# A change to a kernel

A Trainium2 kernel in raw Bass. Each change is traced through the code before it is run; then its result is given, and at the end why.

## The inputs

From the reference program:

~~~python
D_MODEL = 1024
BATCH = 1
SEQ = 256
DEPTH = 2
N_A_LAYERS = DEPTH // 2
N_B_LAYERS = DEPTH - N_A_LAYERS
QB = 128
DA_HEAD_DIM = 64
DA_HEADS = D_MODEL // (2 * DA_HEAD_DIM)
DA_QK = DA_HEADS * 2 * DA_HEAD_DIM
DA_V = DA_HEADS * 2 * DA_HEAD_DIM
DA_IN = 2 * DA_QK + DA_V + DA_V
LAMBDA_INIT = tuple(0.8 - 0.6 * math.exp(-0.3 * l) for l in range(N_A_LAYERS))
SB_HEAD_DIM = 64
SB_HEADS = D_MODEL // SB_HEAD_DIM
SB_W = SB_HEADS * SB_HEAD_DIM
SB_IN = SB_W + SB_W
ROPE_THETA = 500000.0
ROT_DIM = DA_HEAD_DIM // 4
RMS_EPS = 1e-6
N_AB_LAYERS = (DEPTH + 1) // 2
N_C_LAYERS = DEPTH // 2
M_HEADS = 4
M_QK_DIM = 64
M_V_DIM = 128
M_CHUNK = 64
GATE_SOFTCAP = 15.0
G_HEADS = 4
G_K_DIM = 128
G_V_DIM = 128
G_CHUNK = 64
SHORT_CONV = 4
C_HEADS = 8
C_K_DIM = D_MODEL // C_HEADS
C_V_DIM = D_MODEL // C_HEADS
C_CHUNK = 32
D_FF = 2816
FFN_CONV = 3
EPS = 1e-6
M_QK = M_HEADS * M_QK_DIM
M_V = M_HEADS * M_V_DIM
G_QK = G_HEADS * G_K_DIM
G_V = G_HEADS * G_V_DIM
def setup_inputs(seed=0):
    out = dict(first_inputs(seed))
    for name, value in second_inputs(seed + 1).items():
        if name != "x":
            out[name + "_2"] = value
    return out
def setup_inputs(seed=0):
    import zlib
    import numpy as np
    out = dict(_drawn_inputs(seed))
    spreads = {}
    factors = {'a_q_norm': 3.567,
     'a_k_norm': 3.083,
     'a_lk2': 8.0,
     'a_subln': 2.781,
     'kv_norm': 4.094,
     'b_norm': 3.904,
     'norm_gains_2': 3.275,
     'ab_m_norm_2': 8.0,
     'ab_g_a_log_2': 8.0,
     'ab_g_dt_bias_2': 3.098,
     'ab_g_norm_2': 8.0,
     'c_lb_logits_2': 8.0,
     'c_norm_2': 8.0,
     'ffn_conv_b_2': 8.0}
    for name, (base, spread) in spreads.items():
        noise = np.random.default_rng([zlib.crc32(name.encode()), seed]).standard_normal(out[name].shape)
        drawn = base * np.exp(spread * noise) if base else spread * noise
        out[name] = __import__('jax').numpy.asarray(drawn.astype(out[name].dtype))
    for name, factor in factors.items():
        out[name] = (out[name] * factor).astype(out[name].dtype)
    return out
~~~

## The kernel

This version passes the check below. Parts that the changes do not touch are left out, as marked.

~~~python
# ... lines 1 to 3 stand in the diff
from concourse import mybir
F32 = mybir.dt.float32
F32R = mybir.dt.float32r
I32 = mybir.dt.int32
ALU = mybir.AluOpType
ACT = mybir.ActivationFunctionType
AX = mybir.AxisListType
P = 128
D = 1024
S = 256
ST = S // P
KT = D // P
NC = 512
EPS = 1e-6
DA_HEADS, DA_DIM = 8, 64
SB_HEADS, SB_DIM = 16, 64
M_HEADS, G_HEADS, C_HEADS = 4, 4, 8
D_FF = 2816
FT = D_FF // P
LAMBDA_INIT = 0.8 - 0.6 * math.exp(-0.3 * 0)
ROPE_THETA, ROT = 500000.0, 16
LEVELS = [1, 2, 4, 8, 16, 32, 64]
NEG = -1.0e30
PK = 2
PIECE = PK * NC
RAW, SPLIT, AHEAD = 6, 3, 2
SCR = 13312
AB_MQK, AB_MV, AB_MO, AB_MG, AB_GQKV, AB_GG, AB_GAB = 0, 512, 1024, 1536, 1544, 3080, 3592
ROW = {}
def _rows():
# ... lines 34 to 41 left out
    for l in range(2):
        for i, name in enumerate(("tap0", "tap1", "tap2", "bias")):
            ROW[f"{name}_{l}"] = (2 + 2 * l + i // 2) * P + (i % 2) * 2 * FT
_rows()
ROW_COUNTS = [105, 48, 88, 88, 88, 88]
# ... lines 47 to 59 stand in the diff
    def put(name, value):
        at, n = CONST[name]
        t[:, at:at + n] = value
    put("ident", r == c)
    put("upper", r <= c)
    put("after", r > c)
# ... lines 66 to 75 left out
    half = ROT // 2
# ... lines 77 to 92 left out
        self.queue, self.done, self.value = queue, nc.alloc_semaphore(f"{name}_done"), {}
# ... lines 94 to 96 left out
    def mark(self, *step):
        self.count += 1
        if step:
            self.value[step] = self.count
        return 1
    def also(self, *step):
        self.value[step] = self.count
    def wait_ge(self, other, *step):
        value = other.value.get(step, 1)
        if self.met.get(other.done.name, 0) < value:
            self.met[other.done.name] = value
            self.q.wait_ge(other.done, value)
def build(nc, a, out, table):
# ... lines 110 to 113 left out
    sp = Engine(nc, nc.sync, "sp")
# ... lines 115 to 119 left out
    x_res = sb("x_res", ST, D)
    normed = sb("normed", ST, D)
# ... lines 122 to 124 left out
    scr = sb("scr", SCR)
    def over_scr(name, at, *shape):
        return nc.alloc_sbuf_tensor_at(name, [P, *shape], F32R, offset=scr_at + 4 * at)
    u_t = (sb("u_hi", KT, S, dt=F32R), over_scr("u_lo", SCR - 2048, KT, S))
    u2_t = (sb("u2_hi", KT, S, dt=F32R), over_scr("u2_lo", SCR - 4096, KT, S))
# ... lines 130 to 132 left out
    const = sb("const", N_CONST)
# ... lines 134 to 139 left out
    psum = nc.alloc_psum_tensor("psum", [P, 8, NC], F32)
    def c_(name, lo=0, hi=None):
        at, n = CONST[name]
        return const[:, at + lo:at + (n if hi is None else hi)]
# ... lines 144 to 146 left out
    def view(buf, at, *dims):
        n = 1
        for d in dims:
            n *= d
        v = buf[:, at:at + n]
        if len(dims) == 1:
            return v
        names = "abcd"[:len(dims)]
        return v.rearrange(f"p ({' '.join(names)}) -> p {' '.join(names)}",
                           **{m: d for m, d in zip(names[1:], dims[1:])})
# ... lines 157 to 169 left out
    ident = c_("ident")
    in_const, in_rows, in_gain, in_first = (nc.alloc_semaphore(n) for n in ("in_const", "in_rows", "in_gain",
                                                                           "in_first"))
    in_x = [nc.alloc_semaphore(f"in_x{t}") for t in range(ST)]
# ... lines 174 to 186 left out
    def down_piece(l, j):
        return [[(lambda r: r[:, 0:D], a["ffn_w_down_2"][l, j * P:(j + 1) * P, :])]]
# ... lines 189 to 191 left out
            order += up_pieces(l, j) + down_piece(l, j - 1)
        return order + down_piece(l, FT - 1)
# ... lines 194 to 201 stand in the diff
    plan += chunk_pieces(a["ab_w_out_2"][0, :, :], 0, 2) + ffn_pieces(0)
    plan += chunk_pieces(wc, D, 2) + chunk_pieces(wc, 0, 2) + chunk_pieces(wc, 2 * D, 4)
    plan += chunk_pieces(a["c_w_out_2"][0, :, :], 0, 2) + ffn_pieces(1)
# ... lines 205 to 209 left out
    def act_hi():
        i = act.turn
        act.turn += 1
        if i >= len(plan):
            return
        act.q.wait_ge(arrived[i % RAW], landed[i])
        if i >= SPLIT:
            act.wait_ge(pe, "used", i - SPLIT)
        act.q.activation(w_hi[i % SPLIT][:, :], raw[i % RAW][:, :], ACT.Copy).then_inc(act.done, act.mark("hi", i))
    def dve_lo():
        i = dve.turn
        dve.turn += 1
        if i >= len(plan):
            return
        dve.wait_ge(act, "hi", i)
        dve.q.tensor_tensor(w_lo[i % SPLIT][:, :], raw[i % RAW][:, :], w_hi[i % SPLIT][:, :].bitcast(F32),
                            ALU.subtract).then_inc(dve.done, dve.mark("lo", i))
    def pe_take():
        i = pe.turn
        pe.turn += 1
        pe.wait_ge(dve, "lo", i)
        return i, i % SPLIT
    def mm(o, lhs, rhs, start=True, stop=True, loose=False):
        kw = {"skip_group_check": True} if loose else {}
        return pe.q.matmul(o, lhs, rhs, start=start, stop=stop, **kw)
# ... lines 235 to 239 left out
    def tr(o, src, n=P):
        return pe.q.transpose(o, src, ident[0:n, 0:n])
    def pe_quarter(name, c, i, kind, src_t, u, pair, free=()):
        banks = [2 * pair, 2 * pair + 1]
        n, s = pe_take()
        hi, lo = (view(w[s], 0, PK, NC) for w in (w_hi, w_lo))
        pe.wait_ge(dve, u, "lo", i)
        if i == 0:
            for step in free:
                pe.wait_ge(*step)
        for b in range(2):
            for kk in range(PK):
                k = i * PK + kk
                if kind == "tokens":
                    last = mm3(psum[:, banks[b], :], [v[:, k, b * P:(b + 1) * P] for v in src_t],
                               (hi[:, kk, :], lo[:, kk, :]), k == 0, k == KT - 1)
                else:
                    for f in (2 * b, 2 * b + 1):
                        fs = slice(f * P, (f + 1) * P)
                        last = mm3(psum[:, banks[b], (f % 2) * S:(f % 2 + 1) * S], (hi[:, kk, fs], lo[:, kk, fs]),
                                   [v[:, k, :] for v in src_t], k == 0 and f % 2 == 0, k == KT - 1)
            if b == 1:
                last.then_inc(pe.done, pe.mark("used", n))
            elif i == KT // PK - 1:
                last.then_inc(pe.done, pe.mark("half0", name, c))
        if i == KT // PK - 1:
            pe.also("half1", name, c)
# ... lines 267 to 278 stand in the diff
                         scale=scale).then_inc(act.done, act.mark("ev", name, c))
    def dve_feature_half(name, c, dst, pair, scale=1.0):
        dve.wait_ge(pe, "half1", name, c)
        dve.q.tensor_scalar(dst[:, 2:4, :], psum[:, 2 * pair + 1, :].rearrange("p (f t) -> p f t", f=2), scale, None,
                            ALU.mult).then_inc(dve.done, dve.mark("ev", name, c))
    def evicted(name, c):
        return [(act, "ev", name, c), (dve, "ev", name, c)]
    eps1, eps64 = tiny(1), tiny(1)
    def act_rstd(sums, n, dst, *step, eps=eps1):
        act.wait_ge(pool, "eps")
        act.q.activation(dst, sums, ACT.Ln, scale=1.0 / n, bias=eps).then_inc(act.done, act.mark("ln", *step))
        act.wait_ge(act, "ln", *step)
        act.q.activation(dst, dst, ACT.Exp, scale=-0.5).then_inc(act.done, act.mark("rstd", *step))
    norm_sums = {n: [tiny(1) for _ in range(ST)] for n in ("na", "nb", "n00", "n02", "n10", "n12")}
    norm_rstd = {n: [tiny(1) for _ in range(ST)] for n in norm_sums}
    def act_norm(name, dsts, x_ready):
        sums, rstd = norm_sums[name], norm_rstd[name]
        act.q.preload_act_table_set("natural_log_exp_and_others")
        for t in range(ST):
            if x_ready is None:
                act.q.wait_ge(in_x[t], 16)
            else:
                act.wait_ge(dve, *x_ready, t)
            act.q.activation(normed[:, t, :], x_res[:, t, :], ACT.Square, accum_out=sums[t]).then_inc(
                act.done, act.mark("square", name, t))
            act.wait_ge(act, "square", name, t)
            act_rstd(sums[t], D, rstd[t], name, t)
        act.wait_ge(act, "rstd", name, 1)
        for c in range(2):
            cs = slice(c * NC, (c + 1) * NC)
            act.q.activation(normed[:, 1, cs], x_res[:, 1, cs], ACT.Copy, scale=rstd[1]).then_inc(
                act.done, act.mark("normed1", name, c))
        act_features(name, dsts)
    def dve_norm(name, dsts):
        rstd = norm_rstd[name]
        dve.wait_ge(act, "rstd", name, 0)
        for c in range(2):
            cs = slice(c * NC, (c + 1) * NC)
            dve.q.tensor_scalar(normed[:, 0, cs], x_res[:, 0, cs], rstd[0], None, ALU.mult).then_inc(
                dve.done, dve.mark("normed0", name, c))
# ... lines 319 to 324 stand in the diff
            pe.wait_ge(*step)
        for j in range(2):
            for t in range(ST):
# ... lines 328 to 335 stand in the diff
                                        scale=gain(2 * kk + j) if gain else 1.0)
        last.then_inc(act.done, act.mark("hi", name, kk))
    def dve_feature(name, kk, dsts):
        dve.wait_ge(act, "hi", name, kk)
        for (hi, lo), gain in dsts:
            for j in range(2):
                k, x = 2 * kk + j, psum[:, 4 + kk, j * S:(j + 1) * S]
                if gain:
                    last = dve.q.scalar_tensor_tensor(lo[:, k, :], x, gain(k), hi[:, k, :].bitcast(F32), ALU.mult,
                                                      ALU.subtract)
                else:
                    last = dve.q.tensor_tensor(lo[:, k, :], x, hi[:, k, :].bitcast(F32), ALU.subtract)
        last.then_inc(dve.done, dve.mark(name, "lo", kk))
    def pe_features(name, src, ready, free):
        for kk in range(KT // 2):
            pe_feature(name, src, kk, ready(kk) + free(kk))
    def act_features(name, dsts):
        for kk in range(KT // 2):
            act_feature(name, kk, dsts)
    def dve_features(name, dsts):
        for kk in range(KT // 2):
            dve_feature(name, kk, dsts)
    def features_read(name):
        return lambda kk: [(dve, name, "lo", kk)]
    head_sums = {"M": tiny(ST, 4), "G": tiny(ST, 4), "C": tiny(ST, 8)}
    head_rstd = {"M": tiny(ST, 4), "G": tiny(ST, 4), "C": tiny(ST, 8)}
    def act_head_norm(name, o, sq, ready):
        act.q.preload_act_table_set("natural_log_exp_and_others")
        for step in ready:
            act.wait_ge(*step)
        for t in range(ST):
            act.q.activation(sq[:, t], o[:, t], ACT.Square).then_inc(act.done, act.mark("square", name, t))
        act.wait_ge(dve, "sums", name, 1)
        act_rstd(head_sums[name], P, head_rstd[name], name)
    def dve_head_norm(name, dst, o, gates, heads, sq, ready):
        sums, rstd = head_sums[name], head_rstd[name]
        for step in ready:
# ... lines 373 to 377 left out
            dve.q.tensor_reduce(sums[:, t, :], sq[:, t], AX.X, ALU.add).then_inc(dve.done, dve.mark("sums", name, t))
# ... lines 379 to 387 left out
        for _ in range(8):
            act_hi()
    def dve_add(name, c):
        for t in range(ST):
            dst = x_res[:, t, c * NC:(c + 1) * NC]
            dve.wait_ge(pe, f"half{t}", name, c)
            dve.q.tensor_tensor(dst, psum[:, 2 * c + t, :], dst, ALU.add).then_inc(
                dve.done, dve.mark(name, "x", t) if c else dve.mark(name, "x0", t))
# ... lines 396 to 403 left out
        for step in ready:
# ... lines 405 to 409 left out
        for step in ready:
# ... lines 411 to 419 left out
        for step in ready:
# ... lines 421 to 432 left out
    rows = [view(scr, i * P, P) for i in range(6)]
    def as_rows(src):
        return src.rearrange("(r c) -> r c", c=P)
# ... lines 436 to 465 left out
        for i, src in enumerate((a["ab_m_gate_bias_2"][0, 0, :], a["ab_m_gate_bias_2"][0, 1, :],
                                 a["ab_g_dt_bias_2"][0, :], a["ab_g_a_log_2"][0, :])):
            found.append((gate_col[0:4, i:i + 1], src.rearrange("(n a) -> n a", a=1)))
        return found
    row_loads, gain_loads = row_fetches(), gain_fetches()
    rows_in, gains_in = 16 * len(row_loads), 16 * len(gain_loads)
    def gain_of(name):
        return lambda k: col(name, k)
# ... lines 474 to 498 stand in the diff
        pool.q.memset(eps1, EPS)
        pool.q.memset(eps64, DA_DIM * EPS).then_inc(pool.done, pool.mark("eps"))
        for t in range(ST):
            pool.q.wait_ge(in_x[t], 16)
# ... lines 503 to 511 stand in the diff
            for dst, src in piece:
                sp.q.dma_start(dst(raw[i % RAW]), src).then_inc(arrived[i % RAW], 16)
        sp.wait_ge(dve, "f1", "x", 0)
        sp.wait_ge(dve, "f1", "x", 1)
        sp.q.dma_start(out.rearrange("b (t p) n -> p (b t) n", p=P), x_res[:, :, :]).then_inc(out_written, 16)
        sp.q.wait_ge(out_written, 16)
# ... lines 518 to 529 left out
    lam_p, lam_s, lam_e, neg_lam, sub_gain = tiny(2, DA_DIM), tiny(2), tiny(2), tiny(1), tiny(1)
# ... lines 531 to 540 left out
    def a_chunk(c):
        return proj[:, :, A_COLS[c] * NC:(A_COLS[c] + 1) * NC]
# ... lines 543 to 552 left out
    def pe_a_quarter(n):
        c = 3 + n // 4
        pe_quarter("A", c, n % 4, "tokens", u_t, "na", 0, a_evicted(c - 1))
    def act_a_quarter(n):
        act_hi()
# ... lines 558 to 573 stand in the diff
        if c < 2:
            pe.wait_ge(dve, "cols", 5)
        elif c == 2:
            for step in evicted("A", 1):
# ... lines 578 to 583 left out
        last.then_inc(pe.done, pe.mark("A.turned", c))
    def act_a_square(c):
        for step in evicted("A", c):
# ... lines 587 to 589 left out
        act.q.activation(qk_sq[c % 2], a_chunk(c), ACT.Square).then_inc(act.done, act.mark("A.qk_sq", c))
# ... lines 591 to 596 left out
    def act_a_turned(c):
        act.wait_ge(pe, "A.turned", c)
        act.q.activation(a_feat(c)[:, :, 0:P], b4(A_TURN_BANK[c]), ACT.Copy, scale=qk_col[:, c % 2:c % 2 + 1]).then_inc(
            act.done, act.mark("A.qkT", c))
    def dve_a_turned(c):
        dve.wait_ge(pe, "A.turned", c)
# ... lines 603 to 608 left out
    def dve_a_rope(c):
        x = a_groups(c)
        if c % 2:
            dve.wait_ge(act, "rstd", "A.qk", c)
# ... lines 613 to 653 left out
        for step in evicted("A", 4 + h // 4):
# ... lines 655 to 668 left out
    def act_a_probs(h):
# ... lines 670 to 673 left out
        for t in range(ST):
            for c in range(2):
                g = 2 * (h % 4) + c
                last = act.q.activation(probs[z][:, c, tile_cols[t]], sc[:, c, tile_cols[t]], ACT.Exp,
                                        bias=peak[z][:, t, c:c + 1], scale=qk_rstd[:, 2 * (h // 4), t, g:g + 1],
                                        accum_out=denom[z][:, t, c:c + 1])
# ... lines 680 to 706 left out
    def dve_a_out(h):
        dve.wait_ge(pe, "A.value", h)
        dve.q.tensor_tensor(ao_tok[:, :, h * P:(h + 1) * P], bo[:, 0:S].rearrange("p (t n) -> p t n", t=ST),
                            inv[:, h, :, 0].unsqueeze(2).broadcast_to([P, ST, P]), ALU.mult).then_inc(
            dve.done, dve.mark("A.out", h))
    def pair_cols(e):
        return slice(e * S, (e + 1) * S)
    def act_a_pair_square(e):
        act.wait_ge(dve, "A.out", 2 * e + 1)
        if e >= 2:
            act.wait_ge(dve, "A.ao_sum", e - 2)
        act.q.activation(head_sq[e % 2], ao_tok[:, :, pair_cols(e)], ACT.Square).then_inc(
            act.done, act.mark("A.ao_sq", e))
    def act_a_pair_rstd(e):
        act.wait_ge(dve, "A.ao_sum", e)
        act_rstd(ao_sum[:, e], P, ao_rstd[:, e], "A.ao", e)
    def dve_a_pair_sum(e):
        dve.wait_ge(act, "A.ao_sq", e)
        dve.q.tensor_reduce(ao_sum[:, e], head_sq[e % 2].rearrange("p t (h n) -> p t h n", n=P), AX.X,
                            ALU.add).then_inc(dve.done, dve.mark("A.ao_sum", e))
    def dve_a_pair_gate(e):
        for step in a_evicted(6 + e // 2):
            dve.wait_ge(*step)
        dve.wait_ge(dve, "A.out", 2 * e + 1)
        dve.q.tensor_tensor(normed[:, :, pair_cols(e)], ao_tok[:, :, pair_cols(e)], a_gate[:, :, pair_cols(e)],
                            ALU.mult).then_inc(dve.done, dve.mark("A.gated", e))
    def dve_a_pair_norm(e):
        dve.wait_ge(act, "rstd", "A.ao", e)
        dve.wait_ge(dve, "A.gated", e)
        y = normed[:, :, pair_cols(e)].rearrange("p t (h n) -> p t h n", n=P)
        dve.q.tensor_tensor(y, y, ao_rstd[:, e].unsqueeze(3).broadcast_to([P, ST, 2, P]), ALU.mult).then_inc(
            dve.done, dve.mark("A.heads", e))
# ... lines 739 to 745 stand in the diff
        pe_quarter("Ao", c, i, "tokens", u2_t, "ya", c, free)
# ... lines 747 to 753 stand in the diff
            if i >= 4:
                pe.wait_ge(dve, "cols", i - 4)
            tr(psum[:, 4 + i % 4, 0:n], rows[i][0:n, :], n).then_inc(pe.done, pe.mark("cols", i))
        for i in range(4):
            pe_quarter("A", 2, i, "tokens", u_t, "na", 0, A_BEFORE[2])
# ... lines 759 to 762 left out
        for step in range(DA_HEADS + 2):
# ... lines 764 to 779 left out
        pe_a_out(0)
# ... lines 781 to 806 stand in the diff
        act_a_rstd(1)
        act.wait_ge(dve, "A.lam_s")
        act.q.activation(lam_e, lam_s, ACT.Exp).then_inc(act.done, act.mark("A.lam_e"))
        act_hi()
# ... lines 811 to 817 stand in the diff
            if step == 2:
# ... lines 819 to 830 left out
            if step < DA_HEADS:
# ... lines 832 to 856 stand in the diff
            dve.done, dve.mark("A.neg_lam"))
        dve.wait_ge(dve, "A.neg_lam")
# ... lines 859 to 865 stand in the diff
        for i, (name, half) in enumerate((("cos", 0), ("sin", 1), ("sin", 0), ("cos", 1))):
            last = dve.q.tensor_tensor(
                turns[:, :, i], c_(name).rearrange("p (t d) -> p t d", t=ST).unsqueeze(1).broadcast_to([P, 2, ST, 8]),
                qk_gain[:, :, 8 * half:8 * half + 8].unsqueeze(2).broadcast_to([P, 2, ST, 8]), ALU.mult)
# ... lines 870 to 873 left out
        dve.q.tensor_reduce(lam_s, lam_p, AX.X, ALU.add).then_inc(dve.done, dve.mark("A.lam_s"))
# ... lines 875 to 881 stand in the diff
        dve_lo()
# ... lines 883 to 889 stand in the diff
            dve.q.tensor_copy(cols[:, i * P + skip:i * P + n], psum[:, 4 + i % 4, skip:n]).then_inc(
                dve.done, dve.mark("cols", i))
        dve_lo()
        dve_a_sum(1)
        dve_lo()
        dve_a_rope(1)
        dve_lo()
        dve_a_lambda()
        dve.wait_ge(dve, "cols", 0)
        dve.q.tensor_scalar(sub_gain, col("subln"), 1.0 - LAMBDA_INIT, None, ALU.mult).then_inc(
# ... lines 900 to 906 stand in the diff
            if step == 2:
# ... lines 908 to 914 left out
            if step >= 4:
                dve_a_out(step - 4)
            dve_a_quarter(2 * step + 1)
            if step in (0, 2):
# ... lines 919 to 950 stand in the diff
    work = [view(scr, 1536 + i * 768, 2, 384) for i in range(2)]
    stick = [view(scr, 3072 + i * 768, 2, 384) for i in range(2)]
    sb_z = [psum[:, 4 + 2 * i:6 + 2 * i, 0:384] for i in range(2)]
    HP = SB_HEADS // 2
    def pair_bcast(name):
        return c_(name).unsqueeze(1).broadcast_to([P, 2, 384])
    def b_features(c):
        return (kt if c < 2 else qt)[:, 4 * (c % 2):4 * (c % 2) + 4, :]
    def b_tokens(c):
        return (bv_tok if c < 6 else b_gate)[:, :, (c % 2) * NC:(c % 2 + 1) * NC]
# ... lines 961 to 977 stand in the diff
    lg = cols[:, ROW["lb"]:ROW["lb"] + 16].rearrange("p (l k) -> p l k", l=2)
# ... lines 979 to 981 left out
    def dve_lower_bounds():
# ... lines 983 to 985 left out
        dve.q.tensor_tensor(lbe, lg, lbm.unsqueeze(1).broadcast_to([P, 2, 8]), ALU.subtract).then_inc(
# ... lines 987 to 992 left out
        dve.q.tensor_tensor(lbe, lbe, lbs.unsqueeze(1).broadcast_to([P, 2, 8]), ALU.mult).then_inc(
# ... lines 994 to 1001 left out
        dve.q.tensor_scalar(q_scale, lb, -1.0, 1.0, ALU.mult, ALU.add).then_inc(dve.done, dve.mark("C.lb7"))
# ... lines 1003 to 1013 stand in the diff
            if 0 <= hp < HP:
                i, bank = hp % 2, 2 + hp % 2
                pe.wait_ge(act, "B.stick", hp)
                for s in evicted("B", 4) + evicted("B", 5):
# ... lines 1018 to 1046 left out
                pe_b_quarter(n)
        pe_features("yb", normed, lambda kk: [(dve, "B.gated", 0), (dve, "B.gated", 1)],
# ... lines 1049 to 1060 stand in the diff
            hp = step - 2
            if 0 <= hp < HP:
# ... lines 1063 to 1065 left out
            if 0 <= hp < HP:
# ... lines 1067 to 1072 left out
                act.q.activation(work[i], work[i], ACT.Exp, scale=-1.0).then_inc(act.done, act.mark("B.exp", hp))
# ... lines 1074 to 1077 left out
        for step in evicted("B", 6) + evicted("B", 7):
            act.wait_ge(*step)
        act.q.activation(b_gate, b_gate, ACT.Silu).then_inc(act.done, act.mark("B.gate"))
# ... lines 1081 to 1091 stand in the diff
            hp = step - 3
            if 0 <= hp < HP:
# ... lines 1094 to 1101 left out
                dve.q.scalar_tensor_tensor(stick[hp % 2], sb_z[hp % 2], 0.0, pair_bcast("sb_bias"), ALU.min,
                                           ALU.add).then_inc(dve.done, dve.mark("B.log", hp))
            hp = step - 1
            if 0 <= hp < HP:
# ... lines 1106 to 1112 left out
                dve.q.tensor_tensor(soft[i], soft[i], pair_bcast("sb_mask"), ALU.mult).then_inc(
# ... lines 1114 to 1118 left out
        for t in range(ST):
            dve.q.tensor_tensor(normed[:, t, :], bo_tok[:, t, :], b_gate[:, t, :], ALU.mult).then_inc(
# ... lines 1121 to 1171 left out
        for kk in range(4):
# ... lines 1173 to 1283 left out
    def act_conv(n):
        tiles, taps, stride, base, pair = conv_of(n)
        act.wait_ge(pe, "AB.gates")
        for f in range(4):
            act.wait_ge(pe, f"half{f // 2}", "AB", n)
            act.q.activation(cv[:, tiles + f, :], psum[:, 2 * pair + f // 2, (f % 2) * S:(f % 2 + 1) * S], ACT.Copy,
                             scale=col(taps, 3 * stride + base + f)).then_inc(act.done, act.mark("tap3", n, f))
# ... lines 1291 to 1293 left out
    def dve_conv(n):
        tiles, taps, stride, base, pair = conv_of(n)
        for tap in (2, 1, 0):
            back = 3 - tap
            for f in range(4):
# ... lines 1299 to 1302 left out
                dst, src = cv[:, tiles + f, :], psum[:, 2 * pair + f // 2, (f % 2) * S:(f % 2 + 1) * S]
# ... lines 1304 to 1307 left out
    def pe_ab_quarter(n):
        c = 3 + n // 4
        free = {3: [(dve, "conv", 2)], 4: [(dve, "conv", 3)]}.get(c) or evicted("AB", c - 1)
# ... lines 1311 to 1326 left out
            dve.q.tensor_copy(v1[:, 1, :, 0:P], b4(1)).then_inc(dve.done, dve.mark("ev", "AB", 4))
        elif n % 4 == 3:
            dve_token_half("AB", 3 + n // 4, o_gate if n == 11 else g_gate, 0)
    def pe_ab():
        pe_norm("n00", features_read("yb"))
        pe_gates()
        for n in range(3):
            free = [(dve, "conv", 0)] if n == 2 else [(dve, "Bo", "x", 0), (dve, "Bo", "x", 1)]
# ... lines 1335 to 1401 left out
        for step in evicted("AB", 6):
# ... lines 1403 to 1478 left out
        for step in evicted("AB", 5):
            act.wait_ge(*step)
        act.q.activation(o_gate, o_gate, ACT.Sigmoid).then_inc(act.done, act.mark("AB.o_gate"))
        for step in evicted("AB", 6):
# ... lines 1483 to 1485 left out
        act.q.activation(dm, dm, ACT.Exp, scale=-1.0).then_inc(act.done, act.mark("AB.dm"))
# ... lines 1487 to 1520 left out
        dve.q.tensor_tensor(gu, c_("upper").unsqueeze(1).unsqueeze(1).broadcast_to([P, 4, ST, P]),
                            gcol[:, R_G, :, :].rearrange("p t h -> p h t").unsqueeze(3).broadcast_to([P, 4, ST, P]),
                            ALU.mult).then_inc(dve.done, dve.mark("AB.gu"))
        dve_ab_quarter(1)
        dve.wait_ge(act, "AB.dg")
        dve.q.tensor_tensor(dg, dg, c_("upper").unsqueeze(1).broadcast_to([P, 8, P]), ALU.mult).then_inc(
            dve.done, dve.mark("AB.dg"))
# ... lines 1528 to 1567 left out
        dve.q.tensor_tensor(diag, diag, c_("upper").unsqueeze(1).unsqueeze(1).broadcast_to([P, 4, 2, P]),
                            ALU.mult).then_inc(dve.done, dve.mark("AB.dm_causal"))
# ... lines 1570 to 1652 left out
    def pe_up(l, j):
        for part in range(2):
            n, s = pe_take()
            hi, lo = (view(w[s], 0, 2, KT // 2, P) for w in (w_hi, w_lo))
# ... lines 1657 to 1669 left out
    def act_up(l, j):
# ... lines 1671 to 1675 left out
        for i in range(2):
            last = act.q.activation(conv[j % 2][:, i, :], psum[:, j % 2, i * S:(i + 1) * S], ACT.Identity,
                                    scale=col(f"tap2_{l}", j + i * FT), bias=col(f"bias_{l}", j + i * FT))
# ... lines 1679 to 1785 left out
        before = ("C.kept", i - 3, g) if m >= 6 else ("C.diag", (m - 2) // 2) if m >= 2 else ("n10", "lo", 3)
# ... lines 1787 to 1797 left out
        for step in c_evicted(1) + c_evicted(3):
# ... lines 1799 to 1805 left out
        b, before = c_bank(i, g)
# ... lines 1807 to 1818 left out
        b, before = c_bank(len(LEVELS), g)
# ... lines 1820 to 1832 left out
        dst = c_pair(qd, n, g, 1)
# ... lines 1834 to 1841 left out
        dst = c_pair(kd_f, n, g, 0)
# ... lines 1843 to 1850 left out
        dst = group_att(g).rearrange("p j (b two n) -> p (j b) two n", two=2, n=n)[:, :, 1, :].rearrange(
            "p (j b) n -> p j b n", j=8)
        mask = level_mask(i).rearrange("p (b two n) -> p b two n", two=2, n=n)[:, :, 1, :]
        src = psum[:, c_bank(i, g)[0], :].rearrange("p (j b n) -> p j b n", j=8, n=n)
# ... lines 1855 to 1860 left out
        src = psum[:, c_bank(i, g)[0], :].rearrange("p (j b n) -> p j b n", j=8, n=n)
# ... lines 1862 to 1875 left out
        for step, (i, g) in enumerate(C_STEPS):
# ... lines 1877 to 1885 left out
        for step in c_evicted(4) + c_evicted(5):
# ... lines 1887 to 1916 left out
        for _ in range(4):
# ... lines 1918 to 1927 left out
        for _ in range(4):
# ... lines 1929 to 1931 left out
        for step, (i, g) in enumerate(C_STEPS):
# ... lines 1933 to 1976 left out
        for _ in range(4):
# ... lines 1978 to 1988 left out
        for _ in range(3):
# ... lines 1990 to 1995 left out
        for step, (i, g) in enumerate(C_STEPS):
# ... lines 1997 to 2058 left out
    for engine in (pe, act, dve, pool, sp):
# ... lines 2060 to 2077 left out
    table = nc.dram_tensor("in_table", tab.shape, F32, kind="ExternalInput").ap()
# ... lines 2079 to 2082 left out
~~~

## The check

Each version is built for the chip and then run in the instruction-level simulator with its race detector on. The run must end, and the outputs must be finite and agree with the reference within bounds. A version can fail by a data race, a semaphore race, a deadlock, NaN or inf, wrong values, a read of memory that it has not written, or a refusal by the build. The simulator fills memory that was never written with NaN and refuses most reads of bytes that still belong to an earlier tile. The race detector takes semaphore waits and drains, with what follows from them, as order. Queue order serves between TensorE's matmuls and transposes, except in the row-tile case below; on another engine it does not order a compute instruction's write after an earlier compute instruction's read, whatever the distance. It also counts as data races, when nothing orders them, two engines on one PSUM bank and 32-partition quadrant, reads included; two matmuls from different row tiles of one tiling mode into one bank and quadrant; and two Pool instructions in which different Q7 cores both read or both write the same 16 partitions, the cores being counted from each operand's start partition. A wait on an engine's compute instruction covers its earlier compute instructions. Most reads of SBUF or PSUM bytes last written under another tensor's name are refused, padding included.

## Change 1, to the kernel above

~~~diff
--- before.py
+++ after.py
@@ -1,3 +1,4 @@
+import itertools
 import math
 import numpy as np
 import concourse.bass as bass
@@ -47,13 +48,14 @@
 CONST = {}
 def _const():
     at = 0
-    for name, n in [("ident", P), ("upper", P), ("after", P), ("sb_neg", P), ("neg_ones", P), ("ones", P),
-                    ("causal_neg", P), ("sb_mask", 3 * P), ("sb_bias", 3 * P), ("levels", P * len(LEVELS)),
-                    ("cos", ST * ROT // 2), ("sin", ST * ROT // 2), ("select", 4 * P)]:
+    for name, n in [("ident", P), ("causal_neg", P), ("cos", ST * ROT // 2), ("sin", ST * ROT // 2), ("upper", P),
+                    ("after", P), ("sb_neg", P), ("neg_ones", P), ("ones", P), ("sb_mask", 3 * P), ("sb_bias", 3 * P),
+                    ("levels", P * len(LEVELS)), ("select", 4 * P)]:
         CONST[name] = (at, n)
         at += n
     return at
 N_CONST = _const()
+FIRST_CONST = CONST["upper"][0]
 def constant_table():
     t = np.zeros((P, N_CONST), np.float32)
     r, c = np.arange(P)[:, None], np.arange(P)[None, :]
@@ -194,8 +196,9 @@
     wa, wkv, wb = a["a_w_in"][0, :, :], a["w_kv"], a["b_w_in"][0, :, :]
     wab, wc = a["ab_w_in_2"][0, :, :], a["c_w_in_2"][0, :, :]
     plan = sum((chunk_pieces(wa, c * NC, 1) for c in (0, 2, 1, 3, 4, 5, 6, 7)), [])
+    A_OUT = [(0, 0), (0, 1), (1, 0), (1, 1), (0, 2), (0, 3), (1, 2), (1, 3)]
     a_out = [chunk_pieces(a["a_w_out"][0, :, :], c * NC, 1) for c in range(2)]
-    plan += [a_out[c][i] for c, i in ((0, 0), (0, 1), (1, 0), (1, 1), (0, 2), (1, 2), (0, 3), (1, 3))]
+    plan += [a_out[c][i] for c, i in A_OUT]
     plan += chunk_pieces(wkv, 0, 2) + chunk_pieces(wb, 0, 2) + chunk_pieces(wkv, D, 2) + chunk_pieces(wb, D, 2)
     plan += chunk_pieces(a["b_w_out"][0, :, :], 0, 2)
     plan += chunk_pieces(wab, AB_GQKV, 3) + chunk_pieces(wab, AB_MQK, 3) + chunk_pieces(wab, AB_GG, 1)
@@ -267,12 +270,22 @@
     def pe_chunk(name, c, kind, src_t, u, pair, free=()):
         for i in range(4):
             pe_quarter(name, c, i, kind, src_t, u, pair, free)
-    def act_token_half(name, c, dst, pair):
+    def act_token_half(name, c, dst, pair, norm=None):
         act.wait_ge(pe, "half0", name, c)
-        act.q.activation(dst[:, 0], psum[:, 2 * pair, :], ACT.Copy).then_inc(act.done, act.mark("ev", name, c))
-    def dve_token_half(name, c, dst, pair):
+        scale = 1.0
+        if norm:
+            act.wait_ge(act, "rstd", norm, 0)
+            scale = norm_rstd[norm][0]
+        act.q.activation(dst[:, 0], psum[:, 2 * pair, :], ACT.Copy, scale=scale).then_inc(
+            act.done, act.mark("ev", name, c))
+    def dve_token_half(name, c, dst, pair, norm=None):
         dve.wait_ge(pe, "half1", name, c)
-        dve.q.tensor_copy(dst[:, 1], psum[:, 2 * pair + 1, :]).then_inc(dve.done, dve.mark("ev", name, c))
+        if norm:
+            dve.wait_ge(act, "rstd", norm, 1)
+            dve.q.tensor_scalar(dst[:, 1], psum[:, 2 * pair + 1, :], norm_rstd[norm][1], None, ALU.mult).then_inc(
+                dve.done, dve.mark("ev", name, c))
+        else:
+            dve.q.tensor_copy(dst[:, 1], psum[:, 2 * pair + 1, :]).then_inc(dve.done, dve.mark("ev", name, c))
     def act_feature_half(name, c, dst, pair, scale=1.0):
         act.wait_ge(pe, "half0", name, c)
         act.q.activation(dst[:, 0:2, :], psum[:, 2 * pair, :].rearrange("p (f t) -> p f t", f=2), ACT.Copy,
@@ -319,6 +332,40 @@
         dve_features(name, dsts)
     def pe_norm(name, free):
         pe_features(name, normed, lambda kk: [(dve, "normed0", name, kk // 2), (act, "normed1", name, kk // 2)], free)
+    def act_rms(name, x_ready):
+        sums, rstd = norm_sums[name], norm_rstd[name]
+        for t in range(ST):
+            if x_ready:
+                act.wait_ge(dve, x_ready, "x0", t)
+                act.wait_ge(dve, x_ready, "x", t)
+            act.q.activation(normed[:, t, :], x_res[:, t, :], ACT.Square, accum_out=sums[t]).then_inc(
+                act.done, act.mark("square", name, t))
+            act.wait_ge(act, "square", name, t)
+            act_rstd(sums[t], D, rstd[t], name, t)
+    rms_diag, rms_row = view(scr, 7936, ST, P), view(scr, 7680, S)
+    def dve_rms_diag(name):
+        for t in range(ST):
+            dve.wait_ge(act, "rstd", name, t)
+            last = dve.q.tensor_scalar(rms_diag[:, t, :], ident, norm_rstd[name][t], None, ALU.mult)
+        last.then_inc(dve.done, dve.mark("rms_diag", name))
+    def pe_rms_row(name, bank, *free):
+        pe.wait_ge(dve, "rms_diag", name)
+        for step in free:
+            pe.wait_ge(*step)
+        for t in range(ST):
+            last = mm(psum[:, bank, t * P:(t + 1) * P], c_("ones"), rms_diag[:, t, :])
+        last.then_inc(pe.done, pe.mark("rms_row", name))
+    def dve_rms_row(name, bank):
+        dve.wait_ge(pe, "rms_row", name)
+        dve.q.tensor_copy(rms_row, psum[:, bank, 0:S]).then_inc(dve.done, dve.mark("rms_row", name))
+    def dve_feature_rms(name, c, dst, pair, scale, norm):
+        dve.wait_ge(dve, "rms_row", norm)
+        for b in range(2):
+            dve.wait_ge(pe, f"half{b}", name, c)
+            last = dve.q.scalar_tensor_tensor(dst[:, 2 * b:2 * b + 2, :],
+                                              psum[:, 2 * pair + b, :].rearrange("p (f t) -> p f t", f=2), scale,
+                                              rms_row.unsqueeze(1).broadcast_to([P, 2, S]), ALU.mult, ALU.mult)
+        last.then_inc(dve.done, dve.mark("ev", name, c))
     def pe_feature(name, src, kk, ready):
         b = 4 + kk
         for step in ready:
@@ -328,8 +375,8 @@
                 last = tr(psum[:, b, (j * ST + t) * P:(j * ST + t + 1) * P],
                           src[:, t, (2 * kk + j) * P:(2 * kk + j + 1) * P])
         last.then_inc(pe.done, pe.mark("turned", name, kk))
-    def act_feature(name, kk, dsts):
-        act.wait_ge(pe, "turned", name, kk)
+    def act_feature(name, kk, dsts, turned=None):
+        act.wait_ge(pe, "turned", turned or name, kk)
         for (hi, lo), gain in dsts:
             for j in range(2):
                 last = act.q.activation(hi[:, 2 * kk + j, :], psum[:, 4 + kk, j * S:(j + 1) * S], ACT.Copy,
@@ -474,25 +521,33 @@
     def pe_start():
         pe.q.wait_ge(in_first, 32)
         tr(psum[:, 0, 0:8], rows[0][0:8, :], 8).then_inc(pe.done, pe.mark("cols0"))
-        pe_norm("na", lambda kk: [])
+        for t in range(ST):
+            pe.q.wait_ge(in_x[t], 16)
+        for kk in range(4):
+            pe_feature("na", x_res, kk, [])
+    NA = [(u_t, gain_of("a_norm"))]
     def act_start():
-        for t in range(ST):
-            act.q.dma_start(x_res[:, t, :], a["x"][0, t * P:(t + 1) * P, :]).then_inc(in_x[t], 16)
-        act.q.dma_start(const[:, 0:P], table[:, 0:P]).then_inc(in_first, 16)
-        act.q.dma_start(rows[0][0:8, :], as_rows(a["a_norm"][0, :])).then_inc(in_first, 16)
-        act_norm("na", [(u_t, gain_of("a_norm"))], None)
+        act.q.dma_start(x_res[:, 0, :], a["x"][0, 0:P, :]).then_inc(in_x[0], 16)
+        act.q.dma_start(const[:, 0:FIRST_CONST], table[:, 0:FIRST_CONST]).then_inc(in_first, 16)
+        act.q.preload_act_table_set("natural_log_exp_and_others")
+        act.wait_ge(dve, "cols0")
+        act_feature("na", 0, NA)
+        act_feature("na", 1, NA)
         act_hi()
+        act_feature("na", 2, NA)
+        act_feature("na", 3, NA)
         act_hi()
-        act.q.dma_start(const[:, P:], table[:, P:]).then_inc(in_const, 16)
-        for dst, src in row_loads:
-            act.q.dma_start(dst, src).then_inc(in_rows, 16)
-        for dst, src in gain_loads:
-            act.q.dma_start(dst, src).then_inc(in_gain, 16)
+        for t in range(ST):
+            act.q.wait_ge(in_x[t], 16)
+        act_rms("na", None)
     def dve_start():
         dve.wait_ge(pe, "cols0")
         dve.q.tensor_copy(cols[:, 0:8], psum[:, 0, 0:8]).then_inc(dve.done, dve.mark("cols0"))
-        dve_norm("na", [(u_t, gain_of("a_norm"))])
-        dve_lo()
+        dve_feature("na", 0, NA)
+        dve_feature("na", 1, NA)
+        dve_lo()
+        dve_feature("na", 2, NA)
+        dve_feature("na", 3, NA)
         dve_lo()
     def pool_start():
         w3 = wab.rearrange("(k p) n -> p k n", p=P)
@@ -503,9 +558,21 @@
         pool.q.dma_start(gate_w[:, :, 0:8], w3[:, :, AB_MG:AB_MG + 8]).then_inc(in_gate_w, 16)
         pool.q.dma_start(gate_w[:, :, 8:16], w3[:, :, AB_GAB:AB_GAB + 8]).then_inc(in_gate_w, 16)
     def sp_program():
-        for t in range(ST):
-            sp.q.wait_ge(in_x[t], 16)
+        sp.q.dma_start(x_res[:, 1, :], a["x"][0, P:2 * P, :]).then_inc(in_x[1], 16)
+        sp.q.dma_start(rows[0][0:8, :], as_rows(a["a_norm"][0, :])).then_inc(in_first, 16)
+        rest = iter(row_loads)
         for i, piece in enumerate(plan):
+            if i == 1:
+                for t in range(ST):
+                    sp.q.wait_ge(in_x[t], 16)
+            elif i == 4:
+                for dst, src in gain_loads:
+                    sp.q.dma_start(dst, src).then_inc(in_gain, 16)
+            elif 6 <= i < 11:
+                for dst, src in itertools.islice(rest, 8):
+                    sp.q.dma_start(dst, src).then_inc(in_rows, 16)
+            elif i == 12:
+                sp.q.dma_start(const[:, FIRST_CONST:], table[:, FIRST_CONST:]).then_inc(in_const, 16)
             if i >= RAW:
                 sp.wait_ge(act, "hi", i - RAW)
                 sp.wait_ge(dve, "lo", i - RAW)
@@ -558,16 +625,17 @@
         if n % 4 == 3:
             c = 3 + n // 4
             if c < 6:
-                act_token_half("A", c, a_chunk(c), 0)
+                act_token_half("A", c, a_chunk(c), 0, "na")
             else:
                 for b in range(2):
                     act.wait_ge(pe, f"half{b}", "A", c)
-                    last = act.q.activation(a_chunk(c)[:, b], psum[:, b, :], ACT.Silu)
+                    last = act.q.activation(a_chunk(c)[:, b], psum[:, b, :], ACT.Silu, scale=norm_rstd["na"][b])
                 last.then_inc(act.done, act.mark("ev", "A", c))
+                act.q.preload_act_table_set("natural_log_exp_and_others")
     def dve_a_quarter(n):
         dve_lo()
         if n % 4 == 3 and n < 12:
-            dve_token_half("A", 3 + n // 4, a_chunk(3 + n // 4), 0)
+            dve_token_half("A", 3 + n // 4, a_chunk(3 + n // 4), 0, "na")
     def pe_a_turn(c):
         b = A_TURN_BANK[c]
         pe.wait_ge(dve, "A.rope", c)
@@ -739,7 +807,6 @@
     def pe_a_features(kk):
         pe.wait_ge(act, "A.probs", 6 + kk // 2)
         pe_feature("ya", normed, kk, [(dve, "A.heads", kk)])
-    A_OUT = [(0, 0), (0, 1), (1, 0), (1, 1), (0, 2), (1, 2), (0, 3), (1, 3)]
     def pe_a_out(n):
         c, i = A_OUT[n]
         free = a_evicted(7) if c == 0 else [(act, "A.mixT", DA_HEADS - 1), (dve, "A.out", DA_HEADS - 1)]
@@ -747,7 +814,6 @@
     def pe_a():
         for c in range(2):
             pe_chunk("A", c, "tokens", u_t, "na", a_pair(c), A_BEFORE[c])
-        pe.q.wait_ge(in_const, 16)
         pe.q.wait_ge(in_rows, rows_in)
         for i, n in enumerate(ROW_COUNTS):
             pe.wait_ge(dve, "na", "lo", i % 4)
@@ -781,26 +847,33 @@
         pe_a_values(7)
         pe_a_out(1)
         pe_a_out(2)
+        pe_a_out(3)
         pe_a_features(2)
+        pe_a_out(4)
         pe_a_features(3)
-        for n in range(3, 8):
+        for n in range(5, 7):
             pe_a_out(n)
+        for kk in range(2):
+            pe_nb_feature(kk)
+        pe_a_out(7)
+        for kk in range(2, 4):
+            pe_nb_feature(kk)
     def act_a():
         for _ in range(4):
             act_hi()
-        act_token_half("A", 0, a_chunk(0), 0)
+        act_token_half("A", 0, a_chunk(0), 0, "na")
         act_hi()
         act_a_square(0)
         act_hi()
         act_a_rstd(0)
-        act.q.wait_ge(in_const, 16)
+        act.q.wait_ge(in_first, 32)
         act.q.activation(ident_r[:, :], ident, ACT.Copy)
         act.q.activation(causal_r[:, 0:P], c_("causal_neg"), ACT.Copy)
         act.q.activation(causal_r[:, P:2 * P], ident, ACT.Copy, scale=0.0)
         act.q.activation(causal_r[:, 2 * P:], c_("causal_neg"), ACT.Copy).then_inc(act.done, act.mark("A.causal"))
         act_hi()
         act_hi()
-        act_token_half("A", 1, a_chunk(1), 1)
+        act_token_half("A", 1, a_chunk(1), 1, "na")
         act_hi()
         act_a_square(1)
         act_hi()
@@ -811,7 +884,7 @@
         act.wait_ge(dve, "A.qk_col")
         act_a_turned(0)
         act_hi()
-        act_token_half("A", 2, a_chunk(2), 0)
+        act_token_half("A", 2, a_chunk(2), 0, "na")
         act_a_quarter(0)
         act_a_turned(1)
         for step in range(DA_HEADS + 2):
@@ -832,25 +905,31 @@
                 act_a_probs(step)
             if step == 3:
                 act_a_turned(3)
-            if step >= 8:
-                act_a_pair_square(step - 8)
-                act_a_pair_rstd(step - 8)
             if step < 9:
                 act_a_quarter(2 * step + 2)
-        act_feature("ya", 0, [(u2_t, lambda k: sub_gain)])
+            if step in (6, 8):
+                act_a_pair_square(step // 2 - 3)
+            elif step in (7, 9):
+                act_a_pair_rstd(step // 2 - 3)
+        ya = [(u2_t, lambda k: sub_gain)]
+        act_feature("ya", 0, ya)
         act_a_pair_square(2)
         act_hi()
+        act_feature("ya", 1, ya)
         act_a_pair_rstd(2)
-        act_feature("ya", 1, [(u2_t, lambda k: sub_gain)])
         act_hi()
         act_a_pair_square(3)
+        act_hi()
         act_a_pair_rstd(3)
         act_hi()
+        act_feature("ya", 2, ya)
         act_hi()
-        act_feature("ya", 2, [(u2_t, lambda k: sub_gain)])
-        act_feature("ya", 3, [(u2_t, lambda k: sub_gain)])
-        for _ in range(4):
+        act_feature("ya", 3, ya)
+        for _ in range(3):
             act_hi()
+        for kk in range(4):
+            act_feature("nb", kk, NB)
+        act_rms("nb", "Ao")
     def dve_a_lambda():
         dve.wait_ge(act, "A.lam_e")
         dve.q.tensor_tensor(neg_lam, lam_e[:, 1:2], lam_e[:, 0:1], ALU.subtract).then_inc(
@@ -859,7 +938,7 @@
         dve.q.tensor_scalar(neg_lam, neg_lam, LAMBDA_INIT, None, ALU.subtract).then_inc(dve.done, dve.mark("A.lam"))
     def dve_a_parameters():
         dve.q.wait_ge(in_gain, gains_in)
-        dve.q.wait_ge(in_const, 16)
+        dve.q.wait_ge(in_first, 32)
         for at in (0, 64):
             last = dve.q.memset(qk_col[at:at + ROT, :], 1.0)
         last.then_inc(dve.done, dve.mark("A.qk_col"))
@@ -875,7 +954,7 @@
     def dve_a():
         for _ in range(4):
             dve_lo()
-        dve_token_half("A", 0, a_chunk(0), 0)
+        dve_token_half("A", 0, a_chunk(0), 0, "na")
         dve_lo()
         dve_a_parameters()
         dve_a_sum(0)
@@ -883,7 +962,7 @@
         dve_a_rope(0)
         dve_lo()
         dve_lo()
-        dve_token_half("A", 1, a_chunk(1), 1)
+        dve_token_half("A", 1, a_chunk(1), 1, "na")
         for i, n in enumerate(ROW_COUNTS):
             skip = 8 if i == 0 else 0
             dve.wait_ge(pe, "cols", i)
@@ -900,7 +979,7 @@
             dve.done, dve.mark("A.sub_gain"))
         dve_a_turned(0)
         dve_lo()
-        dve_token_half("A", 2, a_chunk(2), 0)
+        dve_token_half("A", 2, a_chunk(2), 0, "na")
         dve_a_quarter(0)
         dve_a_turned(1)
         for step in range(DA_HEADS + 2):
@@ -919,32 +998,48 @@
                 dve_a_rope(2 + step // 2)
             if step == 3:
                 dve_a_turned(3)
-            if step >= 8:
-                dve_a_pair_gate(step - 8)
-                dve_a_pair_sum(step - 8)
-                dve_a_pair_norm(step - 8)
+            if step == 7:
+                dve_a_pair_sum(0)
+            elif step == 8:
+                dve_a_pair_gate(0)
+                dve_a_pair_norm(0)
+                dve_a_pair_gate(1)
+                dve_a_pair_sum(1)
+            elif step == 9:
+                dve_a_pair_norm(1)
             if step < 9:
                 dve_a_quarter(2 * step + 2)
-        dve_feature("ya", 0, [(u2_t, lambda k: sub_gain)])
+        ya = [(u2_t, lambda k: sub_gain)]
+        dve_feature("ya", 0, ya)
+        dve_a_out(6)
         dve_a_pair_gate(2)
+        dve_feature("ya", 1, ya)
         dve_a_pair_sum(2)
-        dve_a_out(6)
-        dve_feature("ya", 1, [(u2_t, lambda k: sub_gain)])
-        dve_lo()
+        dve_lo()
+        dve_a_out(7)
         dve_a_pair_norm(2)
-        dve_a_out(7)
+        dve_lo()
         dve_a_pair_gate(3)
         dve_a_pair_sum(3)
         dve_lo()
         dve_a_pair_norm(3)
-        dve_lo()
-        dve_lo()
-        dve_feature("ya", 2, [(u2_t, lambda k: sub_gain)])
-        dve_feature("ya", 3, [(u2_t, lambda k: sub_gain)])
-        for _ in range(4):
-            dve_lo()
-        for c in range(2):
-            dve_add("Ao", c)
+        dve_feature("ya", 2, ya)
+        dve_lo()
+        dve_lo()
+        dve_feature("ya", 3, ya)
+        dve_lo()
+        dve_add("Ao", 0)
+        dve_lo()
+        dve_feature("nb", 0, NB)
+        dve_feature("nb", 1, NB)
+        dve_lo()
+        dve_add("Ao", 1)
+        dve_feature("nb", 2, NB)
+        dve_feature("nb", 3, NB)
+    NB, NB2 = [(u_t, gain_of("kv_norm"))], [(u2_t, gain_of("b_norm"))]
+    def pe_nb_feature(kk):
+        pe_feature("nb", x_res, kk, [(dve, "ya", "lo", kk)]
+                   + [(dve, "Ao", "x" if kk // 2 else "x0", t) for t in range(ST)])
     bv_tok, b_gate = view(big, 0, ST, D), view(big, ST * D, ST, D)
     bo_tok = view(big, 2 * ST * D, ST, D)
     soft = [view(scr, i * 768, 2, 384) for i in range(2)]
@@ -961,17 +1056,22 @@
     def pe_b_quarter(n):
         if n < 16:
             c = 4 + n // 4
-            pe_quarter("B", c, n % 4, "tokens", u_t if c < 6 else u2_t, "nb", 0, evicted("B", 2 if c == 4 else c - 1))
+            pe_quarter("B", c, n % 4, "tokens", u_t if c < 6 else u2_t, "nb" if c < 6 else "nb2", 0,
+                       b_evicted(2 if c == 4 else c - 1))
     def act_b_quarter(n):
         if n < 16:
             act_hi()
             if n % 4 == 3:
-                act_token_half("B", 4 + n // 4, b_tokens(4 + n // 4), 0)
+                act_token_half("B", 4 + n // 4, b_tokens(4 + n // 4), 0, "nb")
     def dve_b_quarter(n):
         if n < 16:
             dve_lo()
             if n % 4 == 3:
-                dve_token_half("B", 4 + n // 4, b_tokens(4 + n // 4), 0)
+                dve_token_half("B", 4 + n // 4, b_tokens(4 + n // 4), 0, "nb")
+    def b_evicted(c):
+        return [(dve, "ev", "B", c)] if c < 4 else evicted("B", c)
+    def b_scale(c):
+        return 1.0 if c < 2 else SB_DIM ** -0.5
     def b_quarters(step):
         return range(4 * step, 4 * step + 4) if step < 2 else range(6 + step, 7 + step)
     lbm, lbe, lbs, lb, q_scale = tiny(8), tiny(2, 8), tiny(8), tiny(8), tiny(8)
@@ -1003,11 +1103,15 @@
         dve.wait_ge(dve, "C.lb7")
         dve.q.tensor_scalar(q_scale, q_scale, P ** -0.5, None, ALU.mult).then_inc(dve.done, dve.mark("C.lb"))
     def pe_b():
-        pe_norm("nb", features_read("ya"))
+        pe.q.wait_ge(in_const, 16)
         for c in range(4):
-            before = [(dve, "Ao", "x", 0), (dve, "Ao", "x", 1)] if c < 2 else evicted("B", c - 2)
-            pe_chunk("B", c, "features", u_t if c < 2 else u2_t, "nb", c % 2, before)
-        for step in evicted("B", 1) + evicted("B", 3) + [(dve, "nb", "lo", 3)]:
+            before = {0: [(dve, "Ao", "x0", 0), (dve, "Ao", "x0", 1)],
+                      1: [(dve, "Ao", "x", 1), (dve, "rms_row", "nb")]}.get(c) or b_evicted(c - 2)
+            for i in range(4):
+                pe_quarter("B", c, i, "features", u_t if c < 2 else u2_t, "nb" if c < 2 else "nb2", c % 2, before)
+                if (c, i) == (0, 1):
+                    pe_rms_row("nb", 2, (dve, "Ao", "x", 0))
+        for step in b_evicted(1) + b_evicted(3) + [(dve, "nb2", "lo", 3)]:
             pe.wait_ge(*step)
         for step in range(HP + 3):
             hp = step - 3
@@ -1049,12 +1153,13 @@
                     lambda kk: [(dve, "B.out", HP - 1)])
         pe_add_projection("Bo", "yb", lambda c: [*evicted("B", 7), (dve, "B.out", HP - 1)])
     def act_b():
-        act_norm("nb", [(u_t, gain_of("kv_norm")), (u2_t, gain_of("b_norm"))], ("Ao", "x"))
-        act.q.preload_act_table_set("natural_log_exp_and_others")
         for c in range(4):
-            for _ in range(4):
+            for i in range(4):
                 act_hi()
-            act_feature_half("B", c, b_features(c), c % 2, 1.0 if c < 2 else SB_DIM ** -0.5)
+                if c == 0:
+                    act.wait_ge(pe, "half1", "Ao", 1)
+                    act.wait_ge(dve, "nb", "lo", i)
+                    act_feature("nb2", i, NB2, "nb")
             if c == 0:
                 act_lower_bounds()
         for step in range(HP + 3):
@@ -1081,11 +1186,17 @@
         act_features("yb", [(y_t, None)])
         act_add_projection("Bo")
     def dve_b():
-        dve_norm("nb", [(u_t, gain_of("kv_norm")), (u2_t, gain_of("b_norm"))])
+        dve.q.wait_ge(in_const, 16)
         for c in range(4):
-            for _ in range(4):
+            for i in range(4):
                 dve_lo()
-            dve_feature_half("B", c, b_features(c), c % 2, 1.0 if c < 2 else SB_DIM ** -0.5)
+                if c == 0:
+                    if i == 0:
+                        dve_rms_diag("nb")
+                    if i == 2:
+                        dve_rms_row("nb", 2)
+                    dve_feature("nb2", i, NB2)
+            dve_feature_rms("B", c, b_features(c), c % 2, b_scale(c), "nb")
             if c == 0:
                 dve_lower_bounds()
         for step in range(HP + 3):
~~~

### Trace

1. Hunks in order.
- `CONST` reordered; `FIRST_CONST` = 128+128+16+16 = 288.
- `A_OUT` moved; tail now (0,2),(0,3),(1,2),(1,3), shared by `plan` and `pe_a_out`.
- Token evictions scale by `norm_rstd`.
- New `act_rms` (writes `normed`), `rms_diag` (scr 7936..8191), `rms_row` (scr 7680..7935), `pe_rms_row` (bank 2), `dve_feature_rms`.
- `act_feature` takes `turned`.
- Start: PE transposes raw `x_res` into banks 4..7; one load on `in_x`, one on `in_first`, and those on `in_gain`, `in_rows`, `in_const` shift to SP.
- A: Silu scale and preload; `in_const` waits dropped or replaced by `in_first`; pair norms, `ya`, `Ao` reordered; `nb` transposes added.
- B: `nb2` into `u2_t`, `b_evicted`, ACT feature halves removed, `in_const` waits in `pe_b` and `dve_b`.

2. Loads. `in_first` gets 16 from ACT (`const[:, 0:288]`) and 16 from SP (`rows[0][0:8]`); every printed wait asks 32, the full total. `in_x[0]` and `in_x[1]` get one DMA each; PE and ACT wait 16 on both. `ident`, `causal_neg`, `cos`, `sin` lie below 288. `ones`, `sb_mask`, `sb_bias` are read after `wait_ge(in_const, 16)` in `pe_b` and `dve_b`. `islice(rest, 8)` for i = 6..10 issues at most 40 row loads; `rows_in` is reached only if `row_loads` has at most 40 entries, and that list is left out. SP's piece 10 needs only hi/lo 4, well before PE's `in_rows` wait after piece 7.

3. Start. ACT reads the gain column after `act.wait_ge(dve, "cols0")`. Bank 4+kk passes PE ("turned"), ACT ("hi"), DVE ("lo"). Chunk A0 writes bank 0 after `(dve, "na", "lo", 0)`, which covers the earlier `cols0` copy out of bank 0. The `cols` transposes still wait `"na", "lo", i % 4`. `act_rms("na")` follows hi 1 and precedes hi 2; it needs only `in_x` and `eps`, so nothing cycles.

4. `norm_rstd["na"]` readers. `act_token_half` waits rstd 0, `dve_token_half` waits rstd 1. Silu reads `[1]` on ACT without its own wait. Is that read ordered? `act_a_rstd` sits on the same engine; `act_rstd` contains `act.wait_ge(act, "ln", ...)` on a later instruction (printed mark "rstd","A.qk"), and such a wait covers the earlier Exp. Tokens are on partitions in these chunks, so tile t takes `rstd[t]`: the values match.

5. Piece counts. A is pieces 0..31, Ao 32..39, B from 40. After the step loop ACT issued 1+1+2+4 = 8 `act_hi`; now 1+1+1+1+1+3 = 8, hi 34..41. DVE has 8 `dve_lo` as well. hi i waits used i−3.
- `pe_a_out(3)` (piece 35) needs lo 35, after `dve_a_out(7)` and norm 2; these need value 7 (earlier on PE) and rstd 2 (before hi 35, used 32).
- `pe_a_out(4)` (36, (0,2)) needs lo 36 and ya lo 2; ACT's ya 2 follows hi 37 (used 34) and PE's feature 2, both earlier.
- `pe_a_out(5)` (37, (0,3)) needs ya lo 3; ACT's ya 3 follows hi 38 (used 35). DVE runs lo 37, lo 38, ya 3.
- DVE lo 39 (used 36), `dve_add("Ao", 0)` (piece 37), lo 40 (used 37), nb 0. ACT's nb 0 follows hi 41 (used 38), and PE runs piece 38 before `pe_nb_feature(0)`.
- PE nb 0,1 need x0; piece 39; `dve_add("Ao", 1)` after lo 41; PE nb 2,3; ACT nb 2,3.
Every wait points backward.

6. Pair norms in the loop. Square 0 at ACT step 6 needs `A.out` 1 (DVE step 5). Sum 0 at DVE step 7, rstd 0 at ACT step 7. Step 8: gates 0 and 1 need `a_evicted(6)` (n = 15, step 7) and outs 1 and 3. Sum 1 needs square 1, placed after `act_a_quarter(18)`, which is hi 32 waiting used 29, whose lo is long issued. Step 9: rstd 1, then norm 1. `head_sq` reuse keeps `"A.ao_sum", e - 2`. The write of `head_sq[0]` moves from step 8 to 6; its placement is left out. Both Silu evictions are followed by the Ln/Exp preload, which also replaces the one removed from `act_b`.

7. `nb` transposes. Bank 4+kk is rewritten after `(dve, "ya", "lo", kk)`, which follows ACT's read. kk 0,1 read `x_res` columns 0..511 after both x0 marks, while `dve_add("Ao", 1)` writes 512..1023; kk 2,3 wait x. `u_t` is overwritten after "turned", which on PE follows all A matmuls. `act_rms("nb")` overwrites `normed` after x marks, which follow `half` of Ao and hence the `ya` transposes.

8. `nb2`. Could ACT and DVE meet on bank 4+i? ACT's second read waits `(dve, "nb", "lo", i)`; DVE's waits `"hi", "nb2", i`. Could `u2_t` be overwritten under Ao? `act.wait_ge(pe, "half1", "Ao", 1)` is the mark of piece 39, the last reader. `sb_z` reclaims banks 4..7 after `"nb2", "lo", 3`. Chunks 2,3,6,7 wait "nb2", the others "nb".

9. Bank 2 and the rstd row. `dve_add("Ao", 1)` reads bank 2 at t = 0; `pe_rms_row` waits `"Ao", "x", 0`. Two start/stop matmuls write columns 0..127 and 128..255; the Trainium skill, PSUM page, says a first matmul clears bits, not data, so both halves survive. ones^T·diag gives `rms_row[p, n] = rstd[n]`. Chunk B1 takes banks 2,3 after `"rms_row", "nb"` and `"Ao", "x", 1`. Both scratch views are written as `scr` before being read, lie above `stick` (ends 4608) and below `u2_lo` (9216); earlier users are covered through rstd nb, which follows DVE's x marks. The placement of `kt`/`qt` is left out.

10. B order. lo 42 needs hi 42 (after `act_rms`, used 39); then `rms_diag`, which PE awaits after piece 41. lo 43 and lo 44 need used 40 and 41; `dve_rms_row` follows; lo 45 needs used 42. `dve_feature_rms` waits `rms_row` on its own engine and `half{b}` per bank. It has one PSUM input, an immediate scale and a broadcast SBUF input, the form printed with `pair_bcast`. `wait_ge` falls back to 1 for an unknown step: the removed ACT marks "ev" B 0..3 are avoided by `b_evicted`, and printed `evicted("B", ...)` calls name only 4..7. Chunk 4 takes banks 0,1 after `b_evicted(2)`.

11. Weighing. The printed lines show no unordered pair, no cycle and no change of values: the rstd factor is applied after the matmul instead of before. The riskiest new access is the second read of banks 4..7 writing `u2_t`, closed by `act.wait_ge(dve, "nb", "lo", i)` and `act.wait_ge(pe, "half1", "Ao", 1)`. What remains open lies in omitted lines: the 40-load cap, the place of `head_sq`, and any phase-A use of late constants. The version is expected to pass.

Verdict before the run: it passes the check (chance of passing: 70 in 100).

### Result

The version passed the check. It also gave the right result on a Trainium2 chip.

## Why change 1 passed

A near version failed with a data race:

~~~text
PsumBankConflict: PSUM bank conflict (core 0): Activation READ(psum) and the earlier DVE READ(psum) both use PSUM bank 6, partitions 0-31, and nothing orders them: the earlier instruction is DVE instruction #202 and engine Activation is only synchronized with DVE instructions through #200.
[cut]
~~~

From that version to this one:

~~~diff
--- before.py
+++ after.py
@@ -1159,4 +1159,5 @@
                 if c == 0:
                     act.wait_ge(pe, "half1", "Ao", 1)
+                    act.wait_ge(dve, "nb", "lo", i)
                     act_feature("nb2", i, NB2, "nb")
             if c == 0:
~~~

The exposed place is the second ScalarE read of the transposed `x_res`. Bank `4 + kk` is read by `act_feature("nb")`, then `dve_feature("nb")`, then again by `act_feature("nb2", i, NB2, "nb")`. Before the change ScalarE read each bank in one pass and DVE followed on `"hi"`; now ScalarE returns after DVE. The deciding rule is in the message, and the Trainium skill's page "PSUM — Partial Sum Buffer" agrees: two engines on one bank and quadrant collide, reads against reads included. `act.wait_ge(dve, "nb", "lo", i)` supplies the order.

The near version lacks that line, and the message names bank 6, so i = 2. Banks 4 and 5 stay ordered: `act_rms("nb", "Ao")` waits on the marks of `dve_add("Ao", 1)`, which DVE issues after `dve_feature("nb", 1, NB)`. `dve_feature("nb", 2, NB)` comes after that add. The `act_hi` before i = 2 is piece 44 and waits "used" 41, which depends on no DVE step later than the add. For i = 3, "used" 42 follows "lo" 42, issued after `dve_feature("nb", 3, NB)`. Only bank 6 is left open. Likely #200 is the add's last instruction and #202 the second bank-6 read of `dve_feature("nb", 2, NB)`. The near version on a chip: not run.

The trace in hindsight. Step 8 decided it, and step 11 named the very line whose absence gave the bank 6 conflict; the trace did not work out that only i = 2 depends on it. Step 4 rested on the left-out body of `act_a_rstd`; the Silu read of `norm_rstd["na"][1]` is also ordered through the earlier DVE evictions, which wait on rstd 1 and which PE awaits before reusing the banks. Steps 2, 6 and 9 rested on left-out lines: the length of `row_loads`, and the places of `head_sq`, `kt` and `qt`. The pass settles these for the check: `rows_in` was reached within the 40 loads, and no overlap or early read of late constants was reported.

To carry over. When a change makes an engine read a PSUM bank a second time after another engine has read it, look for a wait on that other engine's read for every bank index. Waits that are already present may cover some indices and leave one open.
